# A change to a kernel

A Trainium2 kernel in Tile. Each change is traced through the code before it is run; then its result is given, and at the end why.

## The reference

~~~python
import jax, jax.numpy as jnp
from jax import lax
import numpy as np
D_MODEL = 1024
BATCH = 1
SEQ = 4096
DEPTH = 1
D_MIX = D_MODEL
NORM_EPS = 1e-6
GLA_HEADS = 4
GLA_DK = 64
GLA_DV = 128
GLA_KW = GLA_HEADS * GLA_DK
GLA_VW = GLA_HEADS * GLA_DV
GLA_GATE_RANK = 16
GLA_TAU = 16.0
GLA_CHUNK = 64
RWKV_HEAD = 64
RWKV_W = D_MIX - GLA_VW
RWKV_HEADS = RWKV_W // RWKV_HEAD
RWKV_DECAY_RANK = 64
RWKV_A_RANK = 64
RWKV_GN_EPS = 64e-5
GLA_SPLITS = (GLA_KW, GLA_KW, GLA_VW, GLA_GATE_RANK, GLA_VW)
RWKV_SHIFT_SPLITS = (RWKV_W, RWKV_W, RWKV_W, RWKV_DECAY_RANK, RWKV_A_RANK)
GLA_IN = sum(GLA_SPLITS)
RWKV_SHIFT_W = sum(RWKV_SHIFT_SPLITS)
RWKV_IN = RWKV_SHIFT_W + RWKV_W
IN_WIDTH = GLA_IN + RWKV_IN
kernel_name = "hymba_gla_rwkv7_hybrid"
def _split(t, sizes):
    idx = np.cumsum(np.array(sizes))[:-1].tolist()
    return jnp.split(t, idx, axis=-1)
def _rmsnorm(x, w):
    xf = x.astype(jnp.float32)
    y = xf * lax.rsqrt(jnp.mean(xf * xf, axis=-1, keepdims=True) + NORM_EPS)
    return (y * w.astype(jnp.float32)).astype(x.dtype)
def _gla_chunked(q, k, v, log_a):
    B, T, H, DK = q.shape
    DV = v.shape[-1]
    C = GLA_CHUNK
    N = T // C
    def to_chunks(t):
        return t.reshape(B, N, C, H, t.shape[-1]).transpose(1, 0, 3, 2, 4)
    qc, kc, vc, gc = to_chunks(q), to_chunks(k), to_chunks(v), to_chunks(log_a)
    b = jnp.cumsum(gc, axis=3)
    b_last = b[:, :, :, -1:, :]
    q_in = qc * jnp.exp(b)
    k_in = kc * jnp.exp(-b)
    k_st = kc * jnp.exp(b_last - b)
    causal = jnp.tril(jnp.ones((C, C), dtype=bool))
    scores = jnp.einsum('nbhid,nbhjd->nbhij', q_in, k_in)
    scores = jnp.where(causal, scores, 0.0)
    o_intra = jnp.einsum('nbhij,nbhjv->nbhiv', scores, vc)
    d_state = jnp.einsum('nbhjd,nbhjv->nbhdv', k_st, vc)
    chunk_decay = jnp.exp(b_last[:, :, :, 0, :])
    def step(S, inp):
        dS, dec = inp
        return S * dec[..., None] + dS, S
    S0 = jnp.zeros((B, H, DK, DV), jnp.float32)
    _, S_prev = lax.scan(step, S0, (d_state, chunk_decay))
    o_inter = jnp.einsum('nbhid,nbhdv->nbhiv', q_in, S_prev)
    o = o_intra + o_inter
    return o.transpose(1, 0, 3, 2, 4).reshape(B, T, H, DV)
def _rwkv7_scan(r, decay, k, v, kk, a):
    B, T, H, N = r.shape
    def step(S, inp):
        r_t, w_t, k_t, v_t, kk_t, a_t = inp
        sa = jnp.einsum('bhvk,bhk->bhv', S, -kk_t)
        S = (S * w_t[:, :, None, :]
             + sa[..., None] * (kk_t * a_t)[:, :, None, :]
             + v_t[..., None] * k_t[:, :, None, :])
        y = jnp.einsum('bhvk,bhk->bhv', S, r_t)
        return S, y
    xs = tuple(t.transpose(1, 0, 2, 3) for t in (r, decay, k, v, kk, a))
    S0 = jnp.zeros((B, H, N, N), jnp.float32)
    _, y = lax.scan(step, S0, xs)
    return y.transpose(1, 0, 2, 3)
def _hybrid_layer(x, norm_w, w_in, gla_gate_up, gla_gate_bias, gla_norm_w,
                  rwkv_mu, rwkv_w0, rwkv_w_up, rwkv_a0, rwkv_a_up, rwkv_k_k,
                  rwkv_k_a, rwkv_r_k, rwkv_ln_w, rwkv_ln_b, w_out):
    B, T, _ = x.shape
    f32 = jnp.float32
    h = _rmsnorm(x, norm_w)
    u = (h @ w_in).astype(f32)
    gla_u, rwkv_u = u[..., :GLA_IN], u[..., GLA_IN:]
    gq, gk, gv, glr, gg = _split(gla_u, GLA_SPLITS)
    log_a = jax.nn.log_sigmoid(glr @ gla_gate_up.astype(f32) + gla_gate_bias.astype(f32)) / GLA_TAU
    q = gq.reshape(B, T, GLA_HEADS, GLA_DK) * (GLA_DK ** -0.5)
    k = gk.reshape(B, T, GLA_HEADS, GLA_DK)
    v = gv.reshape(B, T, GLA_HEADS, GLA_DV)
    o = _gla_chunked(q, k, v, log_a.reshape(B, T, GLA_HEADS, GLA_DK))
    o = o * lax.rsqrt(jnp.mean(o * o, axis=-1, keepdims=True) + NORM_EPS) * gla_norm_w.astype(f32)
    gla_out = o.reshape(B, T, GLA_VW) * jax.nn.silu(gg)
    shifted_cols = rwkv_u[..., :RWKV_SHIFT_W]
    rg = rwkv_u[..., RWKV_SHIFT_W:]
    prev = jnp.pad(shifted_cols, ((0, 0), (1, 0), (0, 0)))[:, :-1]
    mixed = shifted_cols + (prev - shifted_cols) * rwkv_mu.astype(f32)
    r, rk, rv, wl, al = _split(mixed, RWKV_SHIFT_SPLITS)
    w = -jax.nn.softplus(-(rwkv_w0.astype(f32) + jnp.tanh(wl) @ rwkv_w_up.astype(f32))) - 0.5
    decay = jnp.exp(-jnp.exp(w))
    a = jax.nn.sigmoid(rwkv_a0.astype(f32) + al @ rwkv_a_up.astype(f32))
    kk = (rk * rwkv_k_k.astype(f32)).reshape(B, T, RWKV_HEADS, RWKV_HEAD)
    kk = kk / jnp.maximum(jnp.linalg.norm(kk, axis=-1, keepdims=True), 1e-12)
    rk = rk * (1.0 + (a - 1.0) * rwkv_k_a.astype(f32))
    hs = (B, T, RWKV_HEADS, RWKV_HEAD)
    r_h, k_h, v_h = r.reshape(hs), rk.reshape(hs), rv.reshape(hs)
    y = _rwkv7_scan(r_h, decay.reshape(hs), k_h, v_h, kk, a.reshape(hs))
    mu = jnp.mean(y, axis=-1, keepdims=True)
    var = jnp.mean(jnp.square(y - mu), axis=-1, keepdims=True)
    y = ((y - mu) * lax.rsqrt(var + RWKV_GN_EPS)).reshape(B, T, RWKV_W)
    y = y * rwkv_ln_w.astype(f32) + rwkv_ln_b.astype(f32)
    bonus = jnp.sum(r_h * k_h * rwkv_r_k.astype(f32), axis=-1, keepdims=True) * v_h
    rwkv_out = (y + bonus.reshape(B, T, RWKV_W)) * jax.nn.silu(rg)
    merged = jnp.concatenate([gla_out, rwkv_out], axis=-1).astype(x.dtype)
    return x + merged @ w_out
def setup_inputs(seed: int = 0) -> dict:
    key = jax.random.key(seed)
    ks = jax.random.split(key, 20)
    n = jax.random.normal
    L = DEPTH
    return {
        "x": n(ks[0], (BATCH, SEQ, D_MODEL), jnp.float32),
        "norm_w": 1.0 + 0.05 * n(ks[1], (L, D_MODEL), jnp.float32),
        "w_in": n(ks[2], (L, D_MODEL, IN_WIDTH), jnp.float32) * D_MODEL ** -0.5,
        "gla_gate_up": n(ks[3], (L, GLA_GATE_RANK, GLA_KW), jnp.float32) * GLA_GATE_RANK ** -0.5,
        "gla_gate_bias": 0.1 * n(ks[4], (L, GLA_KW), jnp.float32),
        "gla_norm_w": 1.0 + 0.05 * n(ks[5], (L, GLA_DV), jnp.float32),
        "rwkv_mu": jax.random.uniform(ks[6], (L, RWKV_SHIFT_W), jnp.float32),
        "rwkv_w0": jax.random.uniform(ks[7], (L, RWKV_W), jnp.float32, -6.0, -1.0),
        "rwkv_w_up": 0.1 * n(ks[8], (L, RWKV_DECAY_RANK, RWKV_W), jnp.float32),
        "rwkv_a0": 0.1 * n(ks[9], (L, RWKV_W), jnp.float32),
        "rwkv_a_up": 0.1 * n(ks[10], (L, RWKV_A_RANK, RWKV_W), jnp.float32),
        "rwkv_k_k": 0.85 + 0.05 * n(ks[11], (L, RWKV_W), jnp.float32),
        "rwkv_k_a": 1.0 + 0.05 * n(ks[12], (L, RWKV_W), jnp.float32),
        "rwkv_r_k": 0.1 * n(ks[13], (L, RWKV_HEADS, RWKV_HEAD), jnp.float32),
        "rwkv_ln_w": 1.0 + 0.05 * n(ks[14], (L, RWKV_W), jnp.float32),
        "rwkv_ln_b": 0.02 * n(ks[15], (L, RWKV_W), jnp.float32),
        "w_out": n(ks[16], (L, D_MIX, D_MODEL), jnp.float32) * D_MIX ** -0.5,
        "final_norm_w": 1.0 + 0.05 * n(ks[17], (D_MODEL,), jnp.float32),
    }
def reference(x, norm_w, w_in, gla_gate_up, gla_gate_bias, gla_norm_w, rwkv_mu,
              rwkv_w0, rwkv_w_up, rwkv_a0, rwkv_a_up, rwkv_k_k, rwkv_k_a,
              rwkv_r_k, rwkv_ln_w, rwkv_ln_b, w_out, final_norm_w):
    for l in range(DEPTH):
        x = _hybrid_layer(x, norm_w[l], w_in[l], gla_gate_up[l], gla_gate_bias[l],
                          gla_norm_w[l], rwkv_mu[l], rwkv_w0[l], rwkv_w_up[l],
                          rwkv_a0[l], rwkv_a_up[l], rwkv_k_k[l], rwkv_k_a[l],
                          rwkv_r_k[l], rwkv_ln_w[l], rwkv_ln_b[l], w_out[l])
    return _rmsnorm(x, final_norm_w)
_drawn_inputs = setup_inputs
def setup_inputs(seed=0):
    import zlib
    import numpy as np
    out = dict(_drawn_inputs(seed))
    spreads = {}
    factors = {'gla_gate_bias': 3.511,
     'gla_norm_w': 2.685,
     'rwkv_w_up': 4.182,
     'rwkv_a0': 4.006,
     'rwkv_k_k': 3.057,
     'rwkv_k_a': 2.926,
     'rwkv_ln_w': 3.357,
     'rwkv_ln_b': 7.878}
    for name, (base, spread) in spreads.items():
        noise = np.random.default_rng([zlib.crc32(name.encode()), seed]).standard_normal(out[name].shape)
        drawn = base * np.exp(spread * noise) if base else spread * noise
        out[name] = __import__('jax').numpy.asarray(drawn.astype(out[name].dtype))
    for name, factor in factors.items():
        out[name] = (out[name] * factor).astype(out[name].dtype)
    return out
~~~

## The kernel

This version passes the check below. Parts that the changes do not touch are left out, as marked.

~~~python
import math
from contextlib import ExitStack
import concourse.bass as bass
import concourse.tile as tile
from concourse import bass_isa, mybir
from concourse.masks import make_identity
from concourse._compat import with_exitstack
F32 = mybir.dt.float32
F16 = mybir.dt.float16
I32 = mybir.dt.int32
U8 = mybir.dt.uint8
AF = mybir.ActivationFunctionType
# ... lines 13 to 15 left out
DRAM = bass.MemoryType.DRAM
P = 128
DM = 1024
KT = 8
TB = 512
C = 64
NW = {"r": 4, "g": 3, "o": 2}
NSA = 1
NXR = 2
# ... lines 25 to 31 stand in the diff
NC = TB // C
DECAY = math.exp(-0.5)
W_WA = 0
W_R, W_RK, W_RV, W_RG = 1, 5, 9, 13
W_Q, W_K, W_V, W_GG = 17, 19, 21, 25
NWT = 29
# ... lines 38 to 48 left out
PK_FN = 52
NPK = 60
CK_BONES = 0
CK_GONES = 32
CK_C64 = 64
CK_MC = 128
# ... lines 55 to 61 stand in the diff
    nc.scalar.preload_act_table_set("exp_and_others")
    NT = out.shape[1]
    NB = NT // TB
    one = ctx.enter_context(tc.tile_pool(name="one", bufs=1))
    wp = ctx.enter_context(tc.tile_pool(name="wp", bufs=1))
    big = ctx.enter_context(tc.tile_pool(name="big", bufs=1))
    un = ctx.enter_context(tc.tile_pool(name="un", bufs=1))
    rt = ctx.enter_context(tc.tile_pool(name="rt", bufs=1))
    dr = ctx.enter_context(tc.tile_pool(name="dr", bufs=1, space=DRAM))
    psp = ctx.enter_context(tc.tile_pool(name="psp", bufs=1, space=PSUM))
    TABLES = ("pkt", "scl", "invs", "hinv", "mu_s", "omu_s", "carry", "wosc", "woinv", "gnh")
    now = [0.0]
    streams = []
    ready, used, busy = {}, {}, {}
    def parts(ap):
        if ap.tensor.name.rsplit("_", 1)[0] in TABLES:
            return []
        if ap.space == DRAM:
            return [(ap.tensor.name, 0)]
        a = ap.start_partition()
        return [(ap.tensor.name, h) for h in range(a // 64, (a + ap.shape[0] - 1) // 64 + 1)]
    def place(eng, t, d):
        q = busy.setdefault(eng, [])
        while q and q[0][1] < now[0] - 100:
            q.pop(0)
        i = 0
        for i, (a, e) in enumerate(q):
            if t + d <= a:
                break
            t = max(t, e)
        else:
            i = len(q)
        q.insert(i, (t, t + d))
        return t
# ... lines 96 to 100 left out
            clock[0], clock[1] = w, 0.0
        return 1 if clock[2] else 2
    def account(eng, out, ins, d, lag, cols=0):
        rdy = lambda k: (lambda r: r[0] - 0.1 if r[1] == eng and eng in "VSG" else r[0])(ready.get(k, (0.0, "")))
        t = max([0.0] + [rdy(k) for a in ins for k in parts(a)]
# ... lines 106 to 125 stand in the diff
        psum = any(a.space == PSUM for a in ins)
        if eng == "V":
            fast = len(big) == 1 and not psum and op in ("tensor_scalar", "tensor_copy", "tensor_scalar_mul", "tensor_scalar_max")
            return 0.068 + 0.06 * (few > 0) + n / (1920 if fast else 960)
        if eng == "G":
            return 0.42 if op == "partition_all_reduce" else 0.11 + 0.07 * few + n * (2.13 if len(big) > 1 else 0.95) / 960
        t = table[0]
        if f in (AF.Ln, AF.Exp, AF.Tanh):
            table[0] = int(f == AF.Ln)
        return (0.052 if psum else 0.094) + n / 1200 + 0.09 * (few > 0) + 1.2 * (t != table[0])
    class Engine:
        def __init__(self, name, eng):
            self.name, self.eng = name, eng
        def __getattr__(self, op):
# ... lines 140 to 165 stand in the diff
        for x in what:
            if isinstance(x, tuple):
                r = ring.get((x[0], F32))
                for i in range(x[1] if r else 0):
                    y = r[1][(r[0] + i) % len(r[1])]
                    t = max([t] + [used.get(k, 0.0) for k in parts(y)])
            else:
                t = max([t] + [ready.get(k, (0.0, ""))[0] for k in parts(x)])
        return t + EL
    def spawn(gen, prio):
        streams.append([prio, 0.0, None, gen])
    def run():
        while streams:
            can = [s for s in streams if s[2] is None or s[2]()]
            go = [s for s in can if s[1] <= now[0]]
# ... lines 181 to 187 stand in the diff
                streams.remove(s)
                continue
            s[1], s[2] = (now[0], y) if callable(y) else (y, None)
    V, S, G, T, D = (Engine(n, e) for n, e in (("V", nc.vector), ("S", nc.scalar), ("G", nc.gpsimd), ("T", nc.tensor), ("D", nc.sync)))
    ring = {}
    def sb(pool, shape, dt, tag, bufs=1):
        key = (tag, dt)
        if key not in ring:
            ring[key] = [0, [pool.tile(shape, dt, tag=f"{tag}_{i}", name=f"{tag}_{i}") for i in range(bufs)]]
        r = ring[key]
        t = r[1][r[0] % len(r[1])]
        r[0] += 1
        return t
    def tmp():
        return sb(rt, [P, TB], F32, "xr", NXR)
    f4 = lambda t: t.rearrange("p (c t) -> p c t", c=4)
    f3 = lambda t: t.rearrange("p (c t) -> p c t", c=NC)
    xp = [[sb(big, [P, 2, 2, TB], F16, f"x16_{i}_{k}") for k in range(KT // 2)] for i in range(2)]
    x16 = [[x[k // 2][:, k % 2] for k in range(KT)] for x in xp]
    mfree = {k: [sb(big, [P, TB], F32, f"mg{k}{i}") for i in range(n)] for k, n in NM.items()}
# ... lines 208 to 211 left out
    pkt = sb(one, [P, NPK], F32, "pkt")
    D.dma_start(pkt, pk)
    mc = sb(one, [P, 4, P], U8, "mc")
    mg = sb(one, [P, 4, P], U8, "mg")
    bones = sb(one, [P, 32], F32, "bones")
    gones = sb(one, [P, 32], F32, "gones")
    c64 = sb(one, [P, 64], F32, "c64")
    smask = sb(one, [P, TB], U8, "smask")
    gmask = sb(one, [P, TB], U8, "gmask")
# ... lines 221 to 226 stand in the diff
    D.dma_start(wuat, wua)
    gupt = sb(one, [P, 256], F32, "gupt")
    G.memset(gupt, 0.0)
    for g in range(4):
        D.dma_start(gupt[32 * g:32 * g + 16, :], gup)
    half_p = sb(one, [P, 12], F32, "half_p")
    V.tensor_scalar_mul(half_p, pkt[:, PK_W0:PK_W0 + 12], 0.5)
    hka = sb(one, [P, 8], F32, "hka")
    V.tensor_scalar_mul(hka[:, 0:4], pkt[:, PK_KA:PK_KA + 4], 0.5)
# ... lines 236 to 249 left out
    NBUF = 2
# ... lines 251 to 253 left out
    TT = [sb(un, [P, NC, 64], F32, f"TT{i}") for i in range(NBUF)]
# ... lines 255 to 267 left out
    def absmax_scale(src, s_out, i_out, junk=None):
        m = sb(rt, [P, 2], F32, "am", 4)
        if junk is None:
            V.tensor_reduce(m[:, 0:1], src, op=ALU.max, axis=AX.XY if len(src.shape) == 3 else AX.X, apply_absolute_value=True)
        else:
            S.activation(junk, src, AF.Abs, accum_out=m[:, 0:1])
        G.partition_all_reduce(m[:, 1:2], m[:, 0:1], P, bass_isa.ReduceOp.absmax)
        pow2(m[:, 1:2], s_out, i_out)
    raws = [xp[1][i].rearrange("p k a t -> p (k a t)").bitcast(F32).rearrange("p (k t) -> p k t", k=KT) for i in range(4)]
    hls = [wot(), wot()]
    wdr = [dr.tile([2, P, KT, P], F16, tag=f"wdr{i}", name=f"wdr{i}") for i in range(NWT + KT)]
# ... lines 279 to 281 left out
    woinv = sb(one, [P, KT], F32, "woinv")
# ... lines 283 to 285 left out
        S.activation(h, src, AF.Copy, scale=sc)
        V.scalar_tensor_tensor(l, src, sc, h, ALU.mult, ALU.subtract)
    def get_w(i, st="g"):
        if i not in split_done:
            yield lambda: i in split_done
        if st == "o":
            if done["W"] < NWT + KT:
                yield lambda: done["W"] == NWT + KT
            w = wot()
            w = [w[:, 0], w[:, 1]]
        else:
            w = [sb(wp, [P, KT, P], F16, "w" + st, NW[st]) for _ in range(2)]
        for a in range(2):
            D.dma_start(w[a], wdr[i][a])
        return w
    def load_raw(n, i):
        D.dma_start(raws[n % 4], wt[i] if i < NWT else wo[i - NWT])
    def split_w(n, i):
# ... lines 304 to 309 left out
        else:
            iv = invs[:, i:i + 1]
# ... lines 312 to 334 left out
    def newton(src, mul, add, mx, st):
        v = sb(rt, [P, P], F32, "nv" + NEWTON[st])
        y = sb(rt, [P, P], F32, "ny" + st)
        t = sb(rt, [P, P], F32, "nt" + NEWTON[st])
        if mx is not None:
            V.tensor_scalar_max(v, src, mx)
        else:
            V.tensor_scalar(v, src, mul, add, ALU.mult, ALU.add)
        V.tensor_scalar(t.bitcast(I32), v.bitcast(I32), 1, None, ALU.logical_shift_right)
        V.tensor_scalar(y.bitcast(I32), t.bitcast(I32), -1.0, float(0x5F1FFFF9), ALU.mult, ALU.add)
        for a, c in ((-0.703952253, 1.681913948), (-0.5, 1.5000003)):
            V.tensor_tensor(t, y, y, ALU.mult)
            V.scalar_tensor_tensor(t, t, a, v, ALU.mult, ALU.mult)
            V.scalar_tensor_tensor(y, t, c, y, ALU.add, ALU.mult)
        return y
    def stat_mm(ps, ones, src, first=True, last=True):
        for g in range(4):
            T.matmul(ps[32 * g:32 * g + 32, 0:P], lhsT=ones, rhs=src[:, P * g:P * g + P], start=first, stop=last)
    def bcast(rows, heads, o, st):
        d = sb(dr, [heads, 4, P], F32, "bcd" + st, 2)
        if heads == 2:
            D.dma_start(d.rearrange("h g t -> g h t"), rows[0:P:16])
        else:
# ... lines 358 to 365 stand in the diff
        banks.extend(held.pop(st, []))
    def need(st, n=1):
        rel(st)
        while True:
            if len(banks) < n:
                yield lambda: len(banks) >= n
            banks.sort(key=bank_free)
            if len(banks) >= n and bank_free(banks[n - 1]) <= now[0]:
                break
            if len(banks) >= n:
                yield bank_free(banks[n - 1])
        held[st] = [banks.pop(0) for _ in range(n)]
        return held[st] if n > 1 else held[st][0]
    def bank_free(t):
        return max([0.0] + [used.get(k, 0.0) for k in parts(t)])
    def x_block(b):
        acc = sb(rt, [P, TB], F32, "xacc")
        if b == 0:
            ps = yield from need("X")
        for k in range(KT):
            xr = sb(rt, [P, TB], F32, *(("xr", NXR) if b > 0 else (("rk", "rn", "E", "ta", "kf", "r", "v", "cy")[k],)))
# ... lines 387 to 389 left out
            if b == 0:
                S.activation(xr, x, AF.Square)
                stat_mm(ps, gones, xr, k == 0, k == KT - 1)
            elif k == 0:
                S.activation(acc, x, AF.Square)
            else:
                S.activation(xr, x, AF.Square)
                G.tensor_tensor(acc, acc, xr, ALU.add)
        if b > 0:
            yield after(acc)
# ... lines 400 to 408 stand in the diff
                t = sb(rt, [P, TB], F32, "xr", NXR)
                D.dma_start(t, xT[P * k:P * k + P, TB * b:TB * b + TB])
            else:
                t = xfirst[k]
            V.scalar_tensor_tensor(t, t, nwx[:, k:k + 1], rb, ALU.mult, ALU.mult)
# ... lines 414 to 427 stand in the diff
        S.copy(a[:, 0:1], carry[:, j:j + 1])
        S.activation(a[:, 1:TB + 1], ps, AF.Copy, scale=mu_s[:, j:j + 1])
        V.scalar_tensor_tensor(o, ps, omu_s[:, j:j + 1], a[:, 0:TB], ALU.mult, ALU.add)
        rel("r")
        S.copy(carry[:, j:j + 1], a[:, TB:TB + 1])
        return o
    lo, hi = slice(0, 64), slice(64, 128)
    def rwkv_ab(u, p, b, xs, WA):
        de, do, nb, tt = De[u % NBUF], Do[u % NBUF], Nb[u % NBUF], TT[u % NBUF]
        cs_ = slice(P * p, P * p + P)
        tA = lambda tag, n=1: sb(rt, [P, TB], F32, tag, n)
        rk = shift((yield from proj((yield from get_w(W_RK + p, "r")), xs, "r")), 4 + p, tA("rk"))
        rn = tA("rn")
        S.activation(rn, rk, AF.Square, scale=pkt[:, PK_KK + p:PK_KK + p + 1])
        pz = yield from need("r")
        T.matmul(pz, lhsT=wuat[0:64, cs_], rhs=WA[0:64, :], start=True, stop=True)
        E = tA("E")
        S.activation(E, pz, AF.Tanh, scale=0.5, bias=half_p[:, p:p + 1])
# ... lines 446 to 450 left out
        S.activation(E, E, AF.Exp, scale=DECAY)
        EM = f3(E)
        PC = sb(rt, [P, NC, 1], F32, "PC", 3)
        V.tensor_copy(PC, EP[:, :, C:C + 1])
        pa = yield from need("r")
        T.matmul(pa, lhsT=wuat[64:128, cs_], rhs=WA[64:128, :], start=True, stop=True)
        ta = tA("ta")
        S.activation(ta, pa, AF.Tanh, scale=0.5, bias=half_p[:, 4 + p:5 + p])
        kf = tA("kf")
        G.tensor_scalar(kf, ta, hka[:, p:p + 1], hka[:, 4 + p:5 + p], ALU.mult, ALU.add)
        V.tensor_tensor(kf, kf, rk, ALU.mult)
        rel("r")
        yield after(rn)
        pst = yield from need("r")
        stat_mm(pst, bones, rn)
        bcast(newton(pst[:, 0:P], None, None, 1e-24, "a"), 2, rn, "a")
        V.scalar_tensor_tensor(rn, rk, pkt[:, PK_KK + p:PK_KK + p + 1], rn, ALU.mult, ALU.mult)
# ... lines 468 to 474 stand in the diff
            V.tensor_tensor(bk[q_, :, ok], f3(kf)[q_], EM[q_], ALU.mult)
        V.scalar_tensor_tensor(r, r, pkt[:, PK_RK + p:PK_RK + p + 1], kf, ALU.mult, ALU.mult)
        for q_, d_ in ((lo, de), (hi, do)):
            V.tensor_tensor(d_[q_, :, 0:64], f3(rn)[q_], EP[q_, :, 0:C], ALU.mult)
        for q_, ob, ok in ((lo, lo, hi), (hi, hi, lo)):
            V.scalar_tensor_tensor(bk[q_, :, ob], f3(ta)[q_], -0.5, EM[q_], ALU.mult, ALU.mult)
        v = shift((yield from proj((yield from get_w(W_RV + p, "r")), xs, "r")), 8 + p, tA("v"))
        yield after(r)
        pst = yield from need("r")
        stat_mm(pst, bones, r)
        brow = sb(rt, [P, P], F32, "brow", 1)
        S.copy(brow, pst[:, 0:P])
        bv = tA("bv", 2)
        bcast(brow, 2, bv, "b")
        V.tensor_tensor(bv, bv, v, ALU.mult)
        rel("r")
        yield after(bk, de, do)
        for c0 in range(0, NC, 4):
            pe, po = yield from need("r", 2)
            pe, po = f4(pe), f4(po)
            for i in range(4):
                T.matmul(pe[:, i, :], lhsT=bk[0:64, c0 + i, :], rhs=de[0:64, c0 + i, :], start=True, stop=True)
                T.matmul(po[:, i, :], lhsT=bk[64:128, c0 + i, :], rhs=do[64:128, c0 + i, :], start=True, stop=True)
# ... lines 498 to 514 left out
        E = V if u == 4 * NB - 1 else G
# ... lines 516 to 534 left out
        sv = sb(un, [P, NC, 2, 64], F32, "sv", 2)
        pv = (yield from need("r")).rearrange("p (c t) -> p c t", c=NC)
        for c in range(NC):
            t_ = slice(C * c, C * c + C)
            T.matmul(pv[64:128, c, :], lhsT=v[0:64, t_], rhs=c64[0:64, :], start=True, stop=True)
            T.matmul(pv[0:64, c, :], lhsT=v[64:128, t_], rhs=c64[64:128, :], start=True, stop=True)
        S.copy(sv[64:128, :, 0, :], pv[64:128])
        S.copy(sv[0:64, :, 1, :], pv[0:64])
        i = W_RG + p
        pg = yield from proj((yield from get_w(i, "r")), xs, "r")
        tg = tA("rgs", 2)
        S.activation(tg, pg, AF.Tanh, scale=hinv[:, i:i + 1])
        V.scalar_tensor_tensor(tg, tg, 1.0, pg, ALU.add, ALU.mult)
# ... lines 548 to 562 stand in the diff
                         start=True, stop=True)
        for q0 in (0, 64):
            V.tensor_copy(Vs[q0 + 32:q0 + 64], pl[q0 + 32:q0 + 64, 0])
        yield after(Vs)
        for c in range(NC):
            for q0 in (0, 64):
                T.matmul(pl[q0:q0 + 32, 1, c, :], lhsT=Vs[q0 + 32:q0 + 64, c, :], rhs=tt[q0 + 32:q0 + 64, c, 32:64],
# ... lines 570 to 575 stand in the diff
        S.copy(sv[0:64, 0, 0, :], st[0:64])
        V.tensor_copy(sv[64:128, 0, 1, :], st[64:128])
        dd = ((lo, de, 0), (hi, do, 1))
        for c in range(NC):
            pc = pbank("ch").rearrange("p (a t) -> p a t", a=8)
            for q_, d_, e in dd:
                T.matmul(pc[q_, 0, :], lhsT=d_[:, c, 0:64], rhs=sv[:, c, e, :], start=True, stop=True)
            us = sb(rt, [P, 64], F32, "us", 2)
# ... lines 584 to 590 left out
            for q_, d_, e in dd:
                T.matmul(pc[q_, 1, :], lhsT=tt[q_, c, :], rhs=us[q_], start=True, stop=True)
            S.copy(sv[lo, c, 0, :], pc[lo, 1, :])
            S.copy(sv[hi, c, 1, :], pc[hi, 1, :])
            yield after(sv) + XL
            for q_, d_, e in dd:
                T.matmul(pc[q_, 2, :], lhsT=bkt[:, c, q_], rhs=sv[:, c, e, :], start=True, stop=True)
            for q_, d_, e in dd:
                T.matmul(py[q_, c, :], lhsT=sv[q_, c, e, :], rhs=nb[q_, c, 64:128], start=False, stop=True)
# ... lines 600 to 615 stand in the diff
        yield lambda: len(mfree["r"]) > 0
        mgt[4 + p] = mfree["r"].pop(0)
        V.tensor_tensor(mgt[4 + p], y, tg, ALU.mult)
        absmax(mgt, 4 + p, y)
        done["C"] += 1
    def gla_lr(xs):
        yield after(wgs, xs[KT - 1])
        pr = yield from need("G")
# ... lines 624 to 630 left out
        S.activation(glr, pr, AF.Copy, scale=invs[:, NWT:NWT + 1])
# ... lines 632 to 634 left out
    def gla_proj(j, b, xs):
# ... lines 636 to 640 left out
        yield lambda: done["GE"] > n
        ki = g["ki"] = f4(tG("ki"))
        V.scalar_tensor_tensor(ki, f4(pkk), invs[:, i:i + 1], g["bc"], ALU.mult, ALU.mult)
        i = W_Q + j
        pq = yield from proj((yield from get_w(i)), xs)
        qi = g["qi"] = f4(tG("qi"))
        V.scalar_tensor_tensor(qi, f4(pq), invs[:, i:i + 1], g["ep"], ALU.mult, ALU.mult)
        vt = g["vt"] = sb(un, [P, 4, 2 * P], F32, "vt", 1)
# ... lines 649 to 663 stand in the diff
        for e in range(2):
            i = W_GG + 2 * j + e
            pg = yield from proj((yield from get_w(i)), xs)
            yield lambda: done["GH"] >= 2 * n + e - 1
            tg = g[e] = tG("gg", 2)
            S.activation(tg, pg, AF.Tanh, scale=hinv[:, i:i + 1])
            V.scalar_tensor_tensor(tg, tg, 1.0, pg, ALU.add, ALU.mult)
            rel("g")
            done["GG"] += 1
    def gla_pair(j, b, mgt, glr):
# ... lines 674 to 678 left out
        T.matmul(pz, lhsT=gupt[:, P * j:P * j + P], rhs=glr, start=True, stop=True)
        bc, ep = tG("gbc"), tG("gep")
        V.tensor_scalar(bc, pz, gb, 0.0, ALU.add, ALU.min)
        S.activation(ep, pz, AF.Abs, bias=gb)
        S.activation(ep, ep, AF.Exp, scale=-1.0)
        S.activation(ep, ep, AF.Ln, bias=1.0)
# ... lines 685 to 704 left out
        kt, sm = bc, ep
# ... lines 706 to 713 left out
        for c in range(4):
            for e in range(2):
                q_ = slice(64 * e, 64 * e + 64)
# ... lines 717 to 724 left out
        S.activation(gs, t, AF.Copy, scale=nm[:, 3, 3:4])
        for e in range(2):
            h = 2 * j + e
            q_ = slice(64 * e, 64 * e + 64)
# ... lines 729 to 741 left out
            o, rs = tG("go", 2), tG("grs")
# ... lines 743 to 746 left out
            pst = yield from need("G")
# ... lines 748 to 758 left out
        S.activation(junk, mgt[k], AF.Abs, accum_out=mgt[KT][:, k:k + 1])
    def out_block(b, mgt):
        am = sb(rt, [P, 4], F32, "oam", 2)
        absmax_scale(mgt[KT], am[:, 0:1], am[:, 1:2])
        mh = x16[b % 2]
        for k in range(KT):
            S.activation(mh[k][:, 0, :], mgt[k], AF.Copy, scale=am[:, 0:1])
            V.scalar_tensor_tensor(mh[k][:, 1, :], mgt[k], am[:, 0:1], mh[k][:, 0, :], ALU.mult, ALU.subtract)
        acc = sb(rt, [P, TB], F32, "xacc")
        for n in range(KT):
            w = yield from get_w(NWT + n, "o")
            ps = yield from proj(w, mh, "o")
            iv = sb(rt, [P, 1], F32, "iv", 4)
            V.tensor_tensor(iv, am[:, 1:2], woinv[:, n:n + 1], ALU.mult)
            xr = sb(rt, [P, TB], F32, "xr", NXR)
            D.dma_start(xr, xT[P * n:P * n + P, TB * b:TB * b + TB])
            V.scalar_tensor_tensor(mgt[n], ps, iv, xr, ALU.mult, ALU.add)
            rel("o")
            if n == 0:
                S.activation(acc, mgt[n], AF.Square)
            else:
                S.activation(xr, mgt[n], AF.Square)
                G.tensor_tensor(acc, acc, xr, ALU.add)
        yield after(acc)
        pst = yield from need("o")
        stat_mm(pst, gones, acc)
        rs = sb(rt, [P, TB], F32, "xacc")
        bcast(newton(pst[:, 0:P], 1.0 / DM, 1e-6, None, "g"), 1, rs, "g")
        rel("o")
        for n in range(KT):
            V.scalar_tensor_tensor(mgt[n], mgt[n], pkt[:, PK_FN + n:PK_FN + n + 1], rs, ALU.mult, ALU.mult)
# ... lines 790 to 796 stand in the diff
    raw = sb(rt, [P, 1024], F32, "f4", 1).rearrange("p (k t) -> p k t", k=KT)[:, :, 0:16]
    D.dma_start(raw, wg)
    iv = invs[:, NWT:NWT + 1]
    absmax_scale(raw, scl[:, NWT:NWT + 1], iv)
    V.tensor_tensor(iv, iv, nwx[:, 9:10], ALU.mult)
    G.memset(wgs, 0.0)
    split(raw, scl[:, NWT:NWT + 1], wgs[:, 0, :, 0:16], wgs[:, 1, :, 0:16])
    units = {}
    mgts = [[None] * KT + [sb(one, [P, KT], F32, f"mxs{b % 3}")] for b in range(NB)]
    def masks():
        for m_, o_ in ((smask, CK_SM), (gmask, CK_GM)):
# ... lines 808 to 815 left out
    def stream_w():
        o = w_order()
        for n in range(4):
            load_raw(n, o[n])
        masks()
        for n, i in enumerate(o):
# ... lines 822 to 828 stand in the diff
            yield from x_block(b)
            done["X"] += 1
    def stream_a():
        for b in range(NB):
            yield lambda: done["X"] > b
            xs = x16[b % 2]
            WA = shift((yield from proj((yield from get_w(W_WA, "r")), xs, "r")), 12, sb(rt, [P, TB], F32, "wa"))
# ... lines 836 to 844 stand in the diff
            yield lambda: done["X"] > b
            for j in range(2):
                yield lambda: done["GH"] >= 4 * b + 2 * j
                yield from gla_proj(j, b, x16[b % 2])
    def stream_g():
        for b in range(NB):
            yield lambda: done["X"] > b
            glr = yield from gla_lr(x16[b % 2])
            for j in range(2):
                yield from gla_pair(j, b, mgts[b], glr)
# ... lines 855 to 867 stand in the diff
    x = np.asarray(d["x"])[0]
    w = f("w_in")
    RW = 1552
    cols = [np.r_[RW + 1536:RW + 1664]]
# ... lines 872 to 880 left out
    col = lambda a: np.asarray(a).reshape(-1, P).T
    mu = f("rwkv_mu")
    pk = np.concatenate([col(mu[:1536]), col(mu[1536:]), col(f("rwkv_w0")), col(f("rwkv_a0")), col(f("rwkv_k_k")),
                         col(f("rwkv_k_a")), col(f("rwkv_r_k")), col(f("rwkv_ln_w")), col(f("rwkv_ln_b")),
                         col(f("gla_gate_bias")), col(f("gla_norm_w")), col(f("norm_w")),
                         col(d["final_norm_w"])], 1)
    i = np.arange(P)
    ck = np.zeros((P, NCK), np.float32)
    ck[:64, CK_BONES] = 1
    ck[64:, CK_BONES + 16] = 1
    ck[:, CK_GONES] = 1
    ck[:, CK_C64:CK_C64 + 64] = np.tile(np.eye(64) - 1.0 / 64, (2, 1))
    j, t = i[:, None] % 64, np.arange(64)[None]
# ... lines 894 to 899 stand in the diff
def kernel(**inputs):
    import numpy as _np
    import concourse.bacc as _bacc
    import concourse.tile as _tile
# ... lines 904 to 907 left out
    for name, a in _layout(inputs).items():
        a = _np.ascontiguousarray(a)
        arrays[f"in_{name}_dram"] = a
        args.append(nc.dram_tensor(f"in_{name}_dram", a.shape, _mybir.dt.from_np(a.dtype), kind="ExternalInput").ap())
    nt = inputs["x"].shape[1]
    args.append(nc.dram_tensor("out_0_dram", (DM, nt), F32, kind="ExternalOutput").ap())
# ... lines 914 to 918 left out
~~~

## The check

Each version is built for the chip and then run in the instruction-level simulator with its race detector on. The run must end, and the outputs must be finite and agree with the reference within bounds. A version can fail by a data race, a semaphore race, a deadlock, NaN or inf, wrong values, a read of memory that it has not written, or a refusal by the build. The simulator fills memory that was never written with NaN and refuses most reads of bytes that still belong to an earlier tile. Tile gives a tile its slot at its first write; tiles of one tag take their slots in the order in which the code first writes them, while other ready work may be reordered; a deadlock over slots is found when the kernel is built.

## Change 1, to the kernel above

~~~diff
--- before.py
+++ after.py
@@ -25,7 +25,12 @@
 NEWTON = {"a": "a", "g": "a", "c": "c"}
 NM = {"g": 5, "r": 5}
 STEP = 2
-XL = 0.6
+WA_ = 1
+WB_ = 3.0
+DP = 0.1
+DO = 0.6
+SO = 0.5
+XL = 0.05
 EL = 0.0
 PB = {"ch": 1, "y": 1}
 NBK = 6
@@ -55,7 +60,8 @@
 CK_MG = 256
 CK_SM = 384
 CK_GM = 896
-NCK = 1408
+CK_SEL = 1408
+NCK = 1536
 @with_exitstack
 def hymba_kernel(ctx, tc, xT, wt, wg, wo, wua, gup, pk, ck, out):
     nc = tc.nc
@@ -106,20 +112,43 @@
                 + [used.get(k, 0.0) for k in parts(out)]
                 + [rdy(k) for k in parts(out) if eng != "T"])
         if eng == "T":
-            t = max(t, now[0])
+            t0 = t = max(t, now[0])
             d *= tick(t)
             clock[1] += cols
             now[0] = t + d
         else:
             if eng == "D":
-                t = place("H", t, 0.63) + 1.28
+                t0 = place("H", t, 0.63)
+                t = t0 + 1.28
             t = place(eng, t, d)
+            if eng != "D":
+                t0 = t
         for a in ins:
             for k in parts(a):
                 used[k] = max(used.get(k, 0.0), t + d + (0.95 if eng == "D" else 0.1))
         for k in parts(out):
             ready[k] = (t + d + lag, eng)
+        return t0
     table = [0]
+    todo, wkey, rkey = [], {}, {}
+    def whole(ap):
+        if ap.tensor.name.rsplit("_", 1)[0] in TABLES or ap.space == DRAM:
+            return [(ap.tensor.name, 0)]
+        return parts(ap)
+    def put(t0, outs, ins, f):
+        for a in ins + outs:
+            for k in whole(a):
+                t0 = max(t0, wkey.get(k, 0.0))
+        for a in outs:
+            for k in whole(a):
+                t0 = max(t0, rkey.get(k, 0.0))
+        for a in ins:
+            for k in whole(a):
+                rkey[k] = max(rkey.get(k, 0.0), t0)
+        for a in outs:
+            for k in whole(a):
+                wkey[k] = t0
+        todo.append((t0, f))
     def cost(eng, op, ins, n, f):
         big = [a for a in ins if math.prod(a.shape[1:]) > 1 or n == 1]
         few = len(ins) - len(big)
@@ -140,26 +169,28 @@
             f = getattr(self.eng, op)
             def call(*a, **kw):
                 aps = [x for x in list(a) + list(kw.values()) if isinstance(x, bass.AP)]
+                assert aps
                 if aps:
-                    o, ins = aps[0], aps[1:]
+                    o, ins, outs = aps[0], aps[1:], aps[:1]
                     n = max(math.prod(x.shape) // max(x.shape[0], 1) for x in aps)
                     if self.name == "T":
                         r = ins[-1] if op == "matmul" else ins[0]
                         n = math.prod(r.shape) // r.shape[0] if op == "matmul" else r.shape[0]
                         n *= (4 if op == "matmul" else 2) if r.dtype == F32 else 1
                         g = {32: 0.3, 64: 0.75}.get(o.shape[0], 1.0)
-                        account("T", o, ins, g * n / 2400 + 0.0025, 0.25, n * r.shape[0] / 128)
+                        t0 = account("T", o, ins, g * n / 2400 + 0.0025, 0.25, n * r.shape[0] / 128)
                     elif self.name == "D":
                         b = math.prod(o.shape) * (2 if o.dtype == F16 else 4)
-                        account("D", o, ins, max(0.01, b / 3.6e5), 0.95)
+                        t0 = account("D", o, ins, max(0.01, b / 3.6e5), 0.95)
                     else:
                         e = kw.get("accum_out")
                         ins = [x for x in ins if x is not e]
-                        account(self.name, o, ins, cost(self.name, op, ins, n, a[2] if op == "activation" else None), 0.2)
+                        outs = [o] + ([e] if e is not None else [])
+                        t0 = account(self.name, o, ins, cost(self.name, op, ins, n, a[2] if op == "activation" else None), 0.2)
                         if e is not None:
                             for k in parts(e):
                                 ready[k] = (ready[parts(o)[0]][0] + 0.1, self.name)
-                return f(*a, **kw)
+                put(t0, outs, ins, lambda: f(*a, **kw))
             return call
     def after(*what):
         t = 0.0
@@ -181,7 +212,7 @@
             if not go:
                 now[0] = min(s[1] for s in can)
                 continue
-            s = min(go, key=lambda s: s[0])
+            s = min(go, key=lambda s: s[0]() if callable(s[0]) else s[0])
             try:
                 y = next(s[3])
             except StopIteration:
@@ -221,6 +252,8 @@
     D.dma_start(bones, ck[:, CK_BONES:CK_BONES + 32])
     D.dma_start(gones, ck[:, CK_GONES:CK_GONES + 32])
     D.dma_start(c64, ck[:, CK_C64:CK_C64 + 64])
+    sel = sb(one, [P, P], F32, "sel")
+    D.dma_start(sel, ck[:, CK_SEL:CK_SEL + P])
     ident = sb(one, [P, P], F32, "ident")
     make_identity(nc, ident)
     wuat = sb(one, [P, 512], F32, "wuat")
@@ -358,8 +391,17 @@
             D.dma_start(d[0], rows[0:P:32])
         n = P // heads
         D.dma_start(o, d.rearrange("h g t -> h (g t)").unsqueeze(1).broadcast_to((heads, n, TB)))
+    def spread(rows, ps):
+        d = sb(rt, [P, TB], F32, "rk")
+        G.memset(d, 0.0)
+        for g in range(4):
+            q_ = slice(32 * g, 32 * g + 32)
+            S.copy(d[q_, P * g:P * g + P], rows[q_])
+        yield after(d)
+        T.matmul(ps, lhsT=sel, rhs=d, start=True, stop=True)
     def pbank(tag):
         return sb(psp, [P, TB], F32, tag, PB[tag])
+    count = dict.fromkeys("rgo", 0)
     banks = [sb(psp, [P, TB], F32, f"bank{i}") for i in range(NBK)]
     held = {}
     def rel(st):
@@ -400,9 +442,13 @@
             ps = yield from need("X")
             stat_mm(ps, gones, acc)
         y = newton(ps[:, 0:P], 1.0 / DM, 1e-6, None, "g")
-        rel("X")
-        rb = sb(rt, [P, TB], F32, "xacc")
-        bcast(y, 1, rb, "x")
+        if b == 0:
+            rb = yield from need("X")
+            yield from spread(y, rb)
+        else:
+            rel("X")
+            rb = sb(rt, [P, TB], F32, "xacc")
+            bcast(y, 1, rb, "x")
         xs = x16[b % 2]
         for k in range(KT):
             if b > 0:
@@ -414,14 +460,16 @@
             S.copy(xs[k][:, 0, :], t)
             V.tensor_tensor(xs[k][:, 1, :], t, xs[k][:, 0, :], ALU.subtract)
         yield now[0]
-    def proj(w, xs, st="g"):
+        rel("X")
+    def proj(w, xs, st="g", kt=KT):
         yield after(w[0], xs[STEP - 1])
         ps = yield from need(st)
         for n, (a, c) in enumerate(((0, 0), (0, 1), (1, 0))):
-            for k in range(KT):
+            for k in range(kt):
                 if k % STEP == 0 and n + k > 0:
-                    yield after(w[a], xs[k + STEP - 1])
-                T.matmul(ps, lhsT=w[a][:, k, :], rhs=xs[k][:, c, :], start=(n == 0 and k == 0), stop=(n == 2 and k == KT - 1))
+                    yield after(w[a], xs[min(k + STEP, kt) - 1])
+                count[st] += 1
+                T.matmul(ps, lhsT=w[a][:, k, :], rhs=xs[k][:, c, :], start=(n == 0 and k == 0), stop=(n == 2 and k == kt - 1))
         return ps
     def shift(ps, j, o):
         a = sb(rt, [P, TB + 1], F32, "sa", NSA)
@@ -468,7 +516,7 @@
         V.scalar_tensor_tensor(ta, ta, 1.0, rn, ALU.add, ALU.mult)
         r = shift((yield from proj((yield from get_w(W_R + p, "r")), xs, "r")), p, tA("r"))
         bk = sb(un, [P, NC, P], F32, "bk", 2)
-        yield lambda: done["C"] >= u - 1
+        yield lambda: done["CC"] >= u - 1
         for q_, d_ in ((lo, de), (hi, do)):
             V.tensor_tensor(d_[q_, :, 64:128], f3(r)[q_], EP[q_, :, 1:C + 1], ALU.mult)
         for q_, ob, ok in ((lo, lo, hi), (hi, hi, lo)):
@@ -548,15 +596,14 @@
         rel("r")
         units[u] = (de, do, nb, tt, sv, bk, PC, bv, tg)
         done["A"] += 1
-    def rwkv_c(p, b, mgt, st_):
-        de, do, nb, tt, sv, bkt, PC, bv, tg = st_
+    def rwkv_i(nb, tt):
         Ta = sb(rt, [P, NC, 32], F32, "Ta", 1)
         Vs = sb(rt, [P, NC, 32], F32, "Vs", 1)
         yield after(tt, nb)
         for q0 in (0, 64):
             V.transpose(Ta[q0:q0 + 32], tt[q0:q0 + 32, :, 0:32])
-        yield after(Ta, ("y", 1))
-        pl = pbank("y").rearrange("p (a c t) -> p a c t", a=2, c=NC)
+        yield after(Ta)
+        pl = (yield from need("i")).rearrange("p (a c t) -> p a c t", a=2, c=NC)
         for c in range(NC):
             for q0 in (0, 64):
                 T.matmul(pl[q0 + 32:q0 + 64, 0, c, :], lhsT=nb[q0:q0 + 32, c, 32:64], rhs=Ta[q0:q0 + 32, c, :],
@@ -570,6 +617,9 @@
                          start=True, stop=True)
         for q0 in (0, 64):
             S.copy(tt[q0:q0 + 32, :, 32:64], pl[q0:q0 + 32, 1])
+        rel("i")
+    def rwkv_c(p, b, mgt, st_):
+        de, do, nb, tt, sv, bkt, PC, bv, tg = st_
         yield after(tt, bkt, sv, ("y", 1))
         py = pbank("y").rearrange("p (c t) -> p c t", c=NC)
         st = Sst[p]
@@ -600,16 +650,28 @@
             for q_, d_, e in dd:
                 dst = sv[q_, c + 1, e, :] if c < NC - 1 else st[q_]
                 V.scalar_tensor_tensor(dst, pc[q_, 2, :], PC[q_, c], psd[q_], ALU.mult, ALU.add)
-            yield after(sv, ("ch", 1)) + XL
+            if c < NC - 1:
+                yield after(sv, ("ch", 1)) + XL
+        yield now[0]
+        done["CC"] += 1
+        spawn(rwkv_d(p, b, mgt, py, bv, tg), 2.5)
+    def rwkv_d(p, b, mgt, py, bv, tg):
         y = sb(rt, [P, TB], F32, "cy")
         rs = sb(rt, [P, TB], F32, "crs")
         S.copy(y, py.rearrange("p c t -> p (c t)"))
         S.activation(rs, y, AF.Square)
-        yield after(rs, ("ch", 1))
-        pst = pbank("ch")
+        yield after(rs)
+        pst = yield from need("d")
         stat_mm(pst, bones, rs)
-        bcast(newton(pst[:, 0:P], 1.0 / 64, 64e-5, None, "c"), 2, rs, "c")
+        st = newton(pst[:, 0:P], 1.0 / 64, 64e-5, None, "c")
+        if b == NB - 1 and p == 3:
+            rs = yield from need("d")
+            yield from spread(st, rs)
+        else:
+            rel("d")
+            bcast(st, 2, rs, "c")
         V.tensor_tensor(y, y, rs, ALU.mult)
+        rel("d")
         V.scalar_tensor_tensor(y, y, pkt[:, PK_LW + p:PK_LW + p + 1], bv, ALU.mult, ALU.add)
         i = W_RG + p
         G.tensor_scalar(y, y, pkt[:, PK_LB + p:PK_LB + p + 1], hinv[:, i:i + 1], ALU.add, ALU.mult)
@@ -649,15 +711,16 @@
         for m in range(2):
             i = W_V + 2 * j + m
             w = yield from get_w(i)
-            yield after(w[0], w[1])
+            yield after(w[0])
             ps = f4((yield from need("g")))
             for t in range(4):
                 for m_, (a, c) in enumerate(((0, 0), (0, 1), (1, 0))):
+                    if t + m_ > 0:
+                        yield after(w[a])
                     for k in range(KT):
+                        count["g"] += 0.25
                         T.matmul(ps[:, t, :], lhsT=xs[k][:, c, P * t:P * t + P], rhs=w[a][:, k, :],
                                  start=(m_ == 0 and k == 0), stop=(m_ == 2 and k == KT - 1))
-                    if t < 3 or m_ < 2:
-                        yield now[0]
             S.activation(vt[:, :, P * m:P * m + P], ps, AF.Copy, scale=invs[:, i:i + 1])
         rel("g")
         done["GV"] += 1
@@ -790,7 +853,54 @@
             D.dma_start(out[P * n:P * n + P, TB * b:TB * b + TB], mgt[n])
             mfree["g" if n < 4 else "r"].append(mgt[n])
         yield now[0]
-    done = dict.fromkeys(("A", "C", "G", "GE", "GV", "GG", "GH", "O", "X", "W"), 0)
+    def out_last(b, mgt):
+        am = sb(rt, [P, 4], F32, "oam", 2)
+        mh = x16[(b + 1) % 2]
+        def halves(ks, a):
+            absmax_scale(mgt[KT][:, ks[0]:ks[-1] + 1], am[:, a:a + 1], am[:, a + 1:a + 2])
+            for k in ks:
+                S.activation(mh[k][:, 0, :], mgt[k], AF.Copy, scale=am[:, a:a + 1])
+                V.scalar_tensor_tensor(mh[k][:, 1, :], mgt[k], am[:, a:a + 1], mh[k][:, 0, :], ALU.mult, ALU.subtract)
+        w7 = xp[b % 2][0].rearrange("p k a t -> p (k a t)").rearrange("p (n a t) -> p n a t", n=KT, a=2)
+        halves(range(KT - 1), 0)
+        iv = sb(rt, [P, 2, KT], F32, "ivl")
+        V.tensor_scalar_mul(iv[:, 0], woinv, am[:, 1:2])
+        yield lambda: len(mfree["g"]) > 0
+        part = mgt[:KT - 1] + [mfree["g"].pop(0)]
+        for n in range(KT):
+            w = yield from get_w(NWT + n, "o")
+            D.dma_start(w7[:, n], wdr[NWT + n].rearrange("a p k t -> p a k t")[:, :, KT - 1, :])
+            ps = yield from proj(w, mh, "o", KT - 1)
+            xr = sb(rt, [P, TB], F32, "xr", NXR)
+            D.dma_start(xr, xT[P * n:P * n + P, TB * b:TB * b + TB])
+            V.scalar_tensor_tensor(part[n], ps, iv[:, 0, n:n + 1], xr, ALU.mult, ALU.add)
+        rel("o")
+        yield lambda: done["C"] >= 4 * b + 4
+        halves([KT - 1], 2)
+        V.tensor_scalar_mul(iv[:, 1], woinv, am[:, 3:4])
+        yield after(mh[KT - 1], ("ch", 1))
+        pst = pbank("ch")
+        sq = []
+        for n in range(KT + 1):
+            if n < KT:
+                ps = yield from need("o")
+                for m, (a, c) in enumerate(((0, 0), (0, 1), (1, 0))):
+                    T.matmul(ps, lhsT=w7[:, n, a, :], rhs=mh[KT - 1][:, c, :], start=m == 0, stop=m == 2)
+                V.scalar_tensor_tensor(part[n], ps, iv[:, 1, n:n + 1], part[n], ALU.mult, ALU.add)
+                xr = sb(rt, [P, TB], F32, "xr", NXR)
+                S.activation(xr, part[n], AF.Square)
+                sq.append(xr)
+            if n > 0:
+                yield after(sq[n - 1])
+                stat_mm(pst, gones, sq[n - 1], n == 1, n == KT)
+        rs = newton(pst[:, 0:P], 1.0 / DM, 1e-6, None, "g")
+        pb = yield from need("o")
+        yield from spread(rs, pb)
+        for n in range(KT):
+            V.scalar_tensor_tensor(part[n], part[n], pkt[:, PK_FN + n:PK_FN + n + 1], pb, ALU.mult, ALU.mult)
+            D.dma_start(out[P * n:P * n + P, TB * b:TB * b + TB], part[n])
+        yield now[0]
+    done = dict.fromkeys(("A", "C", "G", "GE", "GV", "GG", "GH", "I", "CC", "O", "X", "W"), 0)
     absmax_scale(pkt[:, PK_NW:PK_NW + KT], nwx[:, 8:9], nwx[:, 9:10])
     V.tensor_scalar(nwx[:, 0:KT], pkt[:, PK_NW:PK_NW + KT], nwx[:, 8:9], 1.0 / 32, ALU.mult, ALU.mult)
     V.tensor_scalar_mul(nwx[:, 9:10], nwx[:, 9:10], 32.0)
@@ -822,7 +932,7 @@
             split_w(n, i)
             if n + 4 < len(o):
                 load_raw(n + 4, o[n + 4])
-            yield max(after(hls[n % 2]), now[0] + 4)
+            yield max(after(hls[(n + WA_) % 2]), now[0] + WB_)
     def stream_x():
         for b in range(NB):
             yield lambda: done["O"] >= b - 1 and (b == 0 or done["A"] > 4 * b - 4 and done["W"] == NWT + KT)
@@ -836,9 +946,14 @@
             S.activation(WA[0:64, :], WA[0:64, :], AF.Tanh)
             for p in range(4):
                 yield from rwkv_ab(4 * b + p, p, b, xs, WA)
+    def stream_i():
+        for u in range(4 * NB):
+            yield lambda: done["A"] > u
+            yield from rwkv_i(units[u][2], units[u][3])
+            done["I"] += 1
     def stream_c():
         for u in range(4 * NB):
-            yield lambda: done["A"] > u
+            yield lambda: done["I"] > u
             yield from rwkv_c(u % 4, u // 4, mgts[u // 4], units.pop(u))
     def stream_p():
         for b in range(NB):
@@ -855,13 +970,22 @@
             done["G"] += 1
     def stream_o():
         for b in range(NB):
-            yield lambda: done["C"] >= 4 * b + 4 and done["G"] > b and done["X"] >= min(b + 2, NB)
-            yield from out_block(b, mgts[b])
+            if b < NB - 1:
+                yield lambda: done["C"] >= 4 * b + 4 and done["G"] > b and done["X"] >= b + 2
+                yield from out_block(b, mgts[b])
+            else:
+                yield lambda: done["C"] >= 4 * b + 3 and done["G"] > b and done["A"] == 4 * NB
+                yield from out_last(b, mgts[b])
             done["O"] += 1
-    with tc.manual_schedule(engines={mybir.EngineType.PE}):
-        for prio, gen in enumerate((stream_x(), stream_w(), stream_c(), stream_g(), stream_a(), stream_o(), stream_p())):
+    with tc.manual_schedule(engines={getattr(mybir.EngineType, e) for e in ("PE", "DVE", "Activation", "Pool", "SP")}):
+        late = {"r": lambda: 10 + count["r"] / (17 * 24), "g": lambda: 10 + count["g"] / (12 * 24) + DP,
+                "o": lambda: 10 + count["o"] // (8 * 24) + count["o"] % (8 * 24) / (8 * 24) * SO + DO}
+        for prio, gen in ((0, stream_x()), (1, stream_w()), (2, stream_c()), (3, stream_i()), (4, stream_g()),
+                          (late["r"], stream_a()), (late["o"], stream_o()), (late["g"], stream_p())):
             spawn(gen, prio)
         run()
+        for t0, f in sorted(todo, key=lambda x: x[0]):
+            f()
 def _layout(d):
     import numpy as np
     f = lambda n: np.asarray(d[n])[0]
@@ -894,6 +1018,8 @@
     ck[:, CK_MC:CK_MC + 64] = t > j
     ck[:, CK_MC + 64:CK_MC + 128] = t >= j
     ck[:, CK_MG:CK_MG + 128] = i[None] >= i[:, None]
+    ck[i % 32 == 0, CK_SEL:CK_SEL + 64] = 1
+    ck[i % 32 == 16, CK_SEL + 64:CK_SEL + 128] = 1
     ck[:, CK_SM:CK_SM + TB] = np.arange(TB) % C != 0
     ck[:, CK_GM:CK_GM + TB] = np.arange(TB) % P != 0
     return {"xT": x.T, "wt": wt, "wg": wg, "wo": wo, "wua": wua, "gup": f("gla_gate_up"), "pk": pk, "ck": ck}
~~~

### Trace

1. The diff, hunk by hunk.
- Constants: scheduling weights, `XL` 0.05; `CK_SEL` 1408, `NCK` 1536.
- `account` returns `t0`; new `put`, `whole`, `todo`, `wkey`, `rkey`.
- `Engine.call` defers each instruction into `todo` and returns None; `run` accepts callable priorities.
- New tile `sel` [128,128]; `spread` uses tag "rk" and a PSUM bank; new `count`.
- `x_block`: block 0 spreads into a bank, `rel("X")` moves to the end; `proj` gains `kt`.
- `rwkv_ab` waits on `done["CC"]`; `rwkv_c` splits into `rwkv_i` (bank "i"), `rwkv_c`, `rwkv_d` (bank "d"; tags "cy", "crs").
- `gla_proj`: yields move. `out_last`: `x16`, `xp`, "ivl", "xr", "ch".
- Streams, manual schedule on five engines, sorted emission; `_layout` fills `sel`.

2. Does the sorted emission keep data order? `put` raises `t0` to the last write key of every operand and the last read key of every output. `sorted` is stable, so ties keep trace order. Table tiles and DRAM tensors get one key, others one per 64-partition half. Trace order per key survives, and Tile derives its semaphores from the emitted order.

3. Is any written operand recorded as a read? `outs = aps[:1]` plus `accum_out`. The printed calls put the output first: `dma_start(pkt, pk)`, `partition_all_reduce(m[:, 1:2], ...)`, `matmul(ps...)`. The lambda closes over `a`, `kw`, `f` of its own call; `f` in the final loop is another scope. `make_identity(nc, ident)` is emitted at once, ahead of all readers. Any use of a call's return value would sit in lines left out.

4. State outside the operands. PSUM groups: matmuls into one half of a bank share keys and stay ordered. In `stat_mm` groups g=0,1 write quadrants 0,1 of half 0 and g=2,3 half 1. The Trainium skill, "PSUM — Partial Sum Buffer", states that `first_mm` clears only the written quadrants of the bank, so swapping halves changes no sum. `S.activation(junk, ..., accum_out=...)` is one call and is emitted whole.

5. `spread` values. `gones` has only column 0 set, so `stat_mm` puts group g's statistic on row 32g; `bones` gives rows 32g and 32g+16. Other rows hold zero sums, and `newton` turns 1e-6 or 64e-5 into finite numbers. `d` is zeroed, then row block g lands at columns 128g. `sel` columns 0..63 pick rows with i%32==0; columns 64..127 pick i%32==16.

6. For `rwkv_d` with `bones`, partitions 0..63 get head 0 and 64..127 head 1, which is right. For `gones` (`x_block`, b=0, and `out_last`), partitions 64..127 pick rows 32g+16. In step 5 those rows were said to be zero sums: `lhsT=gones` is [128,32], `ck[:, CK_GONES] = 1` sets the single column 32, so output row 16 of each group sums zero weights. The host code between `np.zeros` and line 893 sets no column 48, and the diff hunk adds only `CK_SEL`, `MC`, `MG`, `SM`, `GM` columns. The old path read only `rows[0:P:32]`, so row 16 never mattered.

7. Following that value. `v = 0 * (1/1024) + 1e-6`, so `newton` returns about 1000 on rows 32g+16. The matmul `T.matmul(ps, lhsT=sel, rhs=d)` gives partition m≥64, column 128g+t, the value `rows[32g+16, t]` = 1000. The right value is the inverse rms of x, near 1. In `x_block(0)`, `V.scalar_tensor_tensor(t, t, nwx[:, k:k + 1], rb, ...)` scales features 64..127 of each k tile by 1000.

8. Does fp16 overflow at `S.copy(xs[k][:, 0, :], t)`? `nwx[:, 0:KT]` is `norm_w` times a power-of-two scale times 1/32. `pow2` is left out, so the target magnitude is not printed. The same helper scales weights and `mgt` before an fp16 hi/lo split, which suggests a maximum placed high in the fp16 range. The 1/32 leaves room for a normalized x up to 32, the bound sqrt(1024) of an rms-normalized row. If `nwx` were M/32 with M about 2^14 to 2^15, then `nwx` is 500 to 1000; times |x| up to 4 and 1000 gives 10^6, beyond 65504. Any M above about 500 overflows. Then hi is inf, and `V.tensor_tensor(xs[k][:, 1, :], t, xs[k][:, 0, :], ALU.subtract)` gives the opposite inf. The matmuls of `proj` sum inf of both signs into NaN.

9. The case of a small M. The projections would be about 700 times too large. The RWKV decay is bounded by tanh, but the GLA gate `min(pz+gb, 0)` reaches hundreds per token, over 16 and summed across a chunk: exponents far above 88. The reference form exp(-b) would overflow to inf for `ki`; those lines are left out. NaN is likely on this branch too.

10. Could a build fault come first? `rb = yield from need("X")` calls `rel("X")`, and may return the bank `ps`; `newton` read it earlier in trace order. The spread matmul has fp32 lhsT [128,128], rhs [128,512], one bank. `rb`, `rs`, `pb` are the single PSUM tensor input of their vector instructions. `G.memset(d)` is SBUF. `S.copy(d[q_...], rows[q_])` starts on quadrant edges. `sel` adds 512 bytes per partition and "ivl" 64; the total cannot be formed.

11. Does `d` on tag "rk" clobber x tile 0? For b=0, `xr` for k=0 is "rk" and holds the squares; later reads use `xfirst[k]`, whose allocation is left out. At unit 31 `done["A"]` is 32, so "rk" is free.

12. `rwkv_d` against `rwkv_c(u+1)`. The body up to `yield after(rs)` copies `py`. After the spawn, `stream_c` (priority 2) runs first, but its first step only yields at `after(tt, bkt, sv, ("y", 1))`. `py` was written by matmuls without a `used` mark, so that time may already be past, and the lines after it that restart the bank are left out. A stream resumed by `stream_c` would go before priority 2.5. The `done["I"] > u` wait and readiness of `tt` usually delay it. A possible wrong-value fault, and two `rwkv_d` sharing `held["d"]`, "cy", "crs" is another; neither is certain.

13. `out_last`. `mh = x16[0]` is free since block 6 finished; `w7` uses `xp[1][0]` after `done["A"] == 32`; shape 2048 = 8·2·128. With `kt` 7, k=6 waits on `xs[6]`. `sq` uses two "xr" slots: trip n writes one slot before `stat_mm` reads `sq[n-1]` in the other. Its final `spread(rs, pb)` repeats step 7: output rows 64..127 of the last block are scaled by 1000.

14. Weighing. The `sel`/`gones` mismatch is certain on every schedule and hits block 0 first. The result is at least wrong values; the fp16 overflow of step 8, carried through the recurrent states, makes non-finite values the likelier first symptom. The faults of step 12 are only possible and come later. The forecast is NaN or inf.

Verdict before the run: it produces NaN or inf (chance of passing: 3 in 100).

### Result

The version produced NaN or inf.

~~~text
NonfiniteError: x16_0_0_0_76 has 29487 nonfinite elements, 44.99359130859375%
~~~

## Trying a fix

Steps 6 to 8 found it. `x16_0_0_0_76` is that fp16 copy; 29487 at 44.99 percent means 65536 elements, so the count fits inside the 32768 of partitions 64 to 127. `gones` must fill row 16 too; one added column serves both mismatched `spread` calls.

~~~diff
--- before.py
+++ after.py
@@ -1014,4 +1014,5 @@
     ck[64:, CK_BONES + 16] = 1
     ck[:, CK_GONES] = 1
+    ck[:, CK_GONES + 16] = 1
     ck[:, CK_C64:CK_C64 + 64] = np.tile(np.eye(64) - 1.0 / 64, (2, 1))
     j, t = i[:, None] % 64, np.arange(64)[None]
~~~

Rows 32g and 32g+16 now hold the same sum, so both halves of `sel` pick the right statistic in `x_block` and `out_last`; `bcast` with one head still reads only rows 32g. No space or instruction is added. What remains is the hidden risk of step 12: overlapping `rwkv_d` streams, which share "cy" and, two units apart, the slots of "bv" and "rgs". That needs a long wait for `mfree` or a bank, so a pass is more likely than not. Chance of passing: 77 in 100.

The patched version stopped with an error in the simulator.

~~~text
RuntimeError: Attempt to read from psum tensor y_0_264 but that data is in the middle of an accumulation group. 
~~~

### A second try, on top of the first

The first fault is gone: the nonfinite `x16_0_0_0_76` no longer stops the run. Another now shows, the one step 12 called possible: a read of `y_0_264`, the bank `py`, inside an open group. `rwkv_c` spawns `rwkv_d` at 2.5, but `stream_c` at 2 is picked first. `S.copy(y, py...)` is not yet traced, so `("y", 1)` sees no reader; with `tt`, `bkt` and `sv` ready the next unit goes on and likely opens a group in left-out lines. The late copy is then emitted behind that start, since `put` keeps trace order. The repair must trace the copy before `stream_c` can resume, so `rwkv_c` does it. "cy" and "crs" must then be free, and likewise the two slots of "bv" and "rgs"; waits on `done["C"]` supply this.

~~~diff
--- before.py
+++ after.py
@@ -529,4 +529,5 @@
         v = shift((yield from proj((yield from get_w(W_RV + p, "r")), xs, "r")), 8 + p, tA("v"))
         yield after(r)
+        yield lambda: done["C"] >= u - 1
         pst = yield from need("r")
         stat_mm(pst, bones, r)
@@ -654,11 +655,12 @@
                 yield after(sv, ("ch", 1)) + XL
         yield now[0]
-        done["CC"] += 1
-        spawn(rwkv_d(p, b, mgt, py, bv, tg), 2.5)
-    def rwkv_d(p, b, mgt, py, bv, tg):
+        yield lambda: done["C"] >= 4 * b + p
         y = sb(rt, [P, TB], F32, "cy")
         rs = sb(rt, [P, TB], F32, "crs")
         S.copy(y, py.rearrange("p c t -> p (c t)"))
         S.activation(rs, y, AF.Square)
+        done["CC"] += 1
+        spawn(rwkv_d(p, b, mgt, y, rs, bv, tg), 2.5)
+    def rwkv_d(p, b, mgt, y, rs, bv, tg):
         yield after(rs)
         pst = yield from need("d")
~~~

The copy is traced in the same step that raises `done["CC"]`, before any matmul of the next unit, so `py` is read with its groups closed, and its `used` mark holds back the next `pbank("y")`. The new waits hold no bank of "r" and ask no more than the old order did, so a deadlock is unlikely. No space is added. Left risks are `out_last` and the left-out lines, which the earlier stops may still hide. Chance of passing: 80 in 100.

The patched version passed the check.

The run passes, so the repair of row 16, the earlier copy of `py` and the waits on `done["C"]` together suffice in the simulator; no chip ran it. The two patches cure both faults. The copy and the waits were not tested apart; a spawn priority below 2 could also order the copy, but would not keep "cy" and "crs" free. The first try's "What remains" was too narrow: the late read of `py` remained as well. "before any matmul of the next unit" is false: `stream_a` and `stream_i` may already have issued some. The group's opening was guessed at left-out lines.

## Why change 1 failed

The deciding rule comes from the code: a zero `lhsT` column gives a zero sum, which an inverse square root turns into 1/sqrt(eps). Before the change `bcast` protected these lines by reading only `rows[0:P:32]`. A chip would apply the same wrong factor (not run).

The second rule also comes from the code: `put` preserves trace order and cannot restore an order that `run` has already lost. Formerly one generator copied `py` before `stream_c` went on.

The trace in hindsight. Steps 6 to 8 decided the first fault. Step 6: "adds only `CK_SEL`, `MC`, `MG`, `SM`, `GM` columns" is false; the hunk adds only the two `CK_SEL` lines. Step 8: "gives 10^6" is low; 500 to 1000 times 4 times 1000 is 2·10^6 to 4·10^6. Its scale was a guess at the left-out `pow2`; with normal x the count supports about 520, which makes step 9's branch unnecessary. The check stopped before any projection or recurrent state of step 14.

Step 10's build doubt is settled: it built. Step 12 was right about `py`: the second run stopped there, by an open accumulation group and not by wrong values. Its other doubt, two `rwkv_d` sharing `held["d"]`, "cy" and "crs", was never shown by a run; the patched version rules it out by a wait. Steps 3 and 11 rested on left-out lines, and the patched version passed with them as they were.

To carry over. When a DMA broadcast of chosen rows is replaced by a selector matmul, check for every caller that each row the selector picks is filled by that caller's ones matrix; an empty row followed by an inverse square root becomes 1/sqrt(eps). When a generator is split, trace the last read of a shared bank before the stream that reuses it can trace its first write to that bank.
